# A change to a kernel

A Trainium2 kernel in raw Bass. Each change is traced through the code before it is run; then its result is given, and at the end why.

## The inputs

From the reference program:

~~~python
D_MODEL = 1024
BATCH = 1
SEQ = 1024
DEPTH = 1
ATT_HEAD_DIM = 64
ATT_HEADS_PER_GROUP = 8
ATT_GROUPS = ((128, 1), (512, 4), (2048, 16))
ATT_N_HEADS = ATT_HEADS_PER_GROUP * len(ATT_GROUPS)
ATT_WIDTH = ATT_N_HEADS * ATT_HEAD_DIM
ATT_OUT_WIDTH = ATT_HEADS_PER_GROUP * ATT_HEAD_DIM
ATT_BLOCK = 128
ROPE_THETA = 500000.0
ROPE_DIM = ATT_HEAD_DIM // 4
HGRN_EXPAND = 128
HGRN_HEADS = D_MODEL // HGRN_EXPAND
HGRN_KEY_DIM = HGRN_EXPAND
HGRN_VAL_DIM = D_MODEL // HGRN_HEADS
HGRN_WIDTH = HGRN_HEADS * HGRN_KEY_DIM
HGRN_V_WIDTH = HGRN_HEADS * HGRN_VAL_DIM
HGRN_CHUNK = 64
N_BRANCH = 2
MIX_IN_WIDTH = 3 * ATT_WIDTH + 2 * HGRN_WIDTH + 2 * HGRN_V_WIDTH + N_BRANCH * D_MODEL
D_FF = 2816
PLE_DIM = 256
ALPHA = (2 * DEPTH) ** 0.25
BETA = (8 * DEPTH) ** -0.25
LN_EPS = 1e-5
RMS_EPS = 1e-6
kernel_name = "hybrid_dilated_attn_hgrn2_macaron_deepnorm"
_drawn_inputs = setup_inputs
def setup_inputs(seed: int = 0) -> dict:
    key = jax.random.key(seed)
    ks = jax.random.split(key, 24)
    f32 = jnp.float32
    def nrm(k, shape, scale):
        return jax.random.normal(k, shape, f32) * scale
    def gain(k, shape):
        return 1.0 + 0.05 * jax.random.normal(k, shape, f32)
    def bias(k, shape):
        return 0.02 * jax.random.normal(k, shape, f32)
    x = jax.random.normal(ks[0], (BATCH, SEQ, D_MODEL), f32)
    p = jax.random.normal(ks[1], (DEPTH, BATCH, SEQ, PLE_DIM), f32)
    start = jax.random.randint(ks[2], (BATCH, 1), 0, 4096, dtype=jnp.int32)
    positions = start + jnp.arange(SEQ, dtype=jnp.int32)[None, :]
    return {
        "x": x,
        "p": p,
        "positions": positions,
        "ffn1_w_in": nrm(ks[3], (DEPTH, D_MODEL, 2 * D_FF), D_MODEL ** -0.5),
        "ffn1_w_out": nrm(ks[4], (DEPTH, D_FF, D_MODEL), BETA * D_FF ** -0.5),
        "ln1_g": gain(ks[5], (DEPTH, D_MODEL)),
        "ln1_b": bias(ks[6], (DEPTH, D_MODEL)),
        "w_mix_in": nrm(ks[7], (DEPTH, D_MODEL, MIX_IN_WIDTH), D_MODEL ** -0.5),
        "hgrn_lb_logits": nrm(ks[8], (DEPTH + 1, HGRN_WIDTH), 0.5),
        "hgrn_norm_g": gain(ks[9], (DEPTH, HGRN_V_WIDTH)),
        "w_proj_attn": nrm(ks[10], (DEPTH, ATT_OUT_WIDTH, D_MODEL), ATT_OUT_WIDTH ** -0.5),
        "w_proj_hgrn": nrm(ks[11], (DEPTH, HGRN_V_WIDTH, D_MODEL), HGRN_V_WIDTH ** -0.5),
        "w_mix_out": nrm(ks[12], (DEPTH, D_MODEL, D_MODEL), BETA * D_MODEL ** -0.5),
        "ln2_g": gain(ks[13], (DEPTH, D_MODEL)),
        "ln2_b": bias(ks[14], (DEPTH, D_MODEL)),
        "ffn2_w_in": nrm(ks[15], (DEPTH, D_MODEL, 2 * D_FF), D_MODEL ** -0.5),
        "ffn2_w_out": nrm(ks[16], (DEPTH, D_FF, D_MODEL), BETA * D_FF ** -0.5),
        "ln3_g": gain(ks[17], (DEPTH, D_MODEL)),
        "ln3_b": bias(ks[18], (DEPTH, D_MODEL)),
        "ple_w_proj": nrm(ks[19], (DEPTH, PLE_DIM, D_MODEL), BETA * PLE_DIM ** -0.5),
        "ple_w_gate": nrm(ks[20], (DEPTH, D_MODEL, D_MODEL), D_MODEL ** -0.5),
    }
def setup_inputs(seed=0):
    import zlib
    import numpy as np
    out = dict(_drawn_inputs(seed))
    spreads = {}
    factors = {'hgrn_lb_logits': 6.108, 'hgrn_norm_g': 7.347, 'ln2_b': 2.962, 'ln3_b': 3.028}
    for name, (base, spread) in spreads.items():
        noise = np.random.default_rng([zlib.crc32(name.encode()), seed]).standard_normal(out[name].shape)
        drawn = base * np.exp(spread * noise) if base else spread * noise
        out[name] = __import__('jax').numpy.asarray(drawn.astype(out[name].dtype))
    for name, factor in factors.items():
        out[name] = (out[name] * factor).astype(out[name].dtype)
    return out
~~~

## The kernel

This version passes the check below. Parts that the changes do not touch are left out, as marked.

~~~python
import math
import numpy as np
import concourse.bass as bass
from concourse import mybir
from contextlib import ExitStack
F32 = mybir.dt.float32
F32R = mybir.dt.float32r
I32 = mybir.dt.int32
U8 = mybir.dt.uint8
ACT = mybir.ActivationFunctionType
ALU = mybir.AluOpType
P = 128
SEQ = 1024
DM = 1024
HALF = 512
KT = DM // P
TT = SEQ // P
D_FF = 2816
FT = D_FF // P
FFN_STEPS = FT // 2
ALPHA = 2.0 ** 0.25
LN_EPS = 1e-5
# ... lines 23 to 25 left out
DH = 64
ROPE_DIM = 16
ROPE_THETA = 500000.0
ATT_SCALE = DH ** -0.5
HEADS = 8
# ... lines 31 to 49 left out
SLOTS = 4
FFN_SLOT = [0, 1, 2, 0, 3, 2]
class Step:
    def __init__(self, sem):
        self.sem, self.count = sem, 0
    def after(self, eng, instruction):
        self.count += 1
        instruction.then_inc(self.sem, 1)
        eng.wait_ge(self.sem, self.count)
class Weights:
    def __init__(self, nc, ctx, dram):
        self.dram = dram
        self.raw = ctx.enter_context(nc.sbuf_tensor("w_raw", [P, RAW_SLOTS, DM], F32))
        self.hi = ctx.enter_context(nc.sbuf_tensor("w_hi", [P, SLOTS, DM], F32R))
        self.lo = ctx.enter_context(nc.sbuf_tensor("w_lo", [P, SLOTS, DM], F32R))
        self.raw_ready = [ctx.enter_context(nc.semaphore(f"w_raw_ready{s}")) for s in range(RAW_SLOTS)]
        self.hi_ready = ctx.enter_context(nc.semaphore("w_hi_ready"))
        self.ready = ctx.enter_context(nc.semaphore("w_ready"))
        self.used = ctx.enter_context(nc.semaphore("w_used"))
    def load(self, sp, base, j, i=0, per=0):
        u = base + j + per * i
        sp.wait_ge(self.ready, u + 1)
        sp.dma_start(self.raw[:, j % 2, :], self.dram[u, :, :]).then_inc(self.raw_ready[j % 2], 16)
    def split_hi(self, act, slot, base, j, i=0, per=0, reuse=3):
        u = base + j + per * i
        act.wait_ge(self.raw_ready[j % 2], 16 * (base // 2 + j // 2 + 1) + 8 * per * i)
        act.wait_ge(self.used, u - reuse + 1 + SLOTS)
        act.activation(self.hi[:, slot, :], self.raw[:, j % 2, :], ACT.Copy).then_inc(self.hi_ready, 1)
    def split_lo(self, dve, slot, base, j, i=0, per=0):
        u = base + j + per * i
# ... lines 80 to 85 stand in the diff
    def past_waits(self, eng):
        eng.sem_inc(self.passed[eng.engine], 1)
def product(pe, out, pairs, start=True, stop=True):
    n = len(pairs)
    for x, (s_hi, s_lo, m_hi, m_lo) in enumerate(pairs):
        pe.matmul(out, s_hi, m_hi, start=start and x == 0, stop=False)
# ... lines 92 to 115 stand in the diff
        def sb(n, shape, dt=F32):
            return ctx.enter_context(nc.sbuf_tensor(f"{name}_{n}", shape, dt))
        def sem(n):
            return ctx.enter_context(nc.semaphore(f"{name}_{n}"))
        acc = K.acc
        silu = sb("silu", [P, 2, HALF])
# ... lines 122 to 167 stand in the diff
                    for h in range(2):
                        n = 2 * f + h
                        act.wait_ge(g_mul, 4 * i + n + 3)
                        act.activation(g_hi[:, f, h * HALF:(h + 1) * HALF], g[:, h, :], ACT.Copy).then_inc(g_high, 1)
# ... lines 172 to 175 left out
                W.split_hi(act, FFN_SLOT[4], base, 4, i, 6)
                silus(1)
                W.split_hi(act, FFN_SLOT[5], base, 5, i, 6)
# ... lines 179 to 210 stand in the diff
                        dve.tensor_tensor(g_lo[:, f, h * HALF:(h + 1) * HALF], g[:, h, :],
                                          g_hi[:, f, h * HALF:(h + 1) * HALF].bitcast(F32),
                                          ALU.subtract).then_inc(g_ready, 1)
# ... lines 214 to 216 left out
                W.split_lo(dve, FFN_SLOT[4], base, 4, i, 6)
                W.split_lo(dve, FFN_SLOT[5], base, 5, i, 6)
# ... lines 219 to 239 stand in the diff
                        W.wait(pe, base, j, i, 6)
# ... lines 241 to 345 stand in the diff
JOB_POS = [5, 6, 7, 8, 8, 9, 10, 10]
NEG = -3.0e38
# ... lines 348 to 353 left out
        first = dj // 2 + 4 * P * (dj % 2)
# ... lines 355 to 383 left out
def attention_block(nc, K):
    W, ps, hT_hi, hT_lo, ident = K.W, K.ps, K.hT_hi, K.hT_lo, K.ident
    USE = score_uses()
    N_USE = len(USE)
    base = ATT_BASE
    with ExitStack() as ctx:
        def sb(n, shape, dt=F32):
            return ctx.enter_context(nc.sbuf_tensor(f"att_{n}", shape, dt))
        def sem(n):
            return ctx.enter_context(nc.semaphore(f"att_{n}"))
        qT = [sb(f"qT{s}", [P, SEQ]) for s in range(2)]
        kT = [sb(f"kT{s}", [P, SEQ]) for s in range(2)]
        V = [sb(f"V{s}", [P, JOBS, P]) for s in range(2)]
# ... lines 397 to 418 left out
        pv_done, out_free = sem("pv_done"), sem("out_free")
# ... lines 420 to 423 left out
        MERGE_STEPS = 11
        block = ctx.enter_context(nc.Block())
# ... lines 426 to 732 left out
def hgrn_block(nc, K):
    W, ps, hT_hi, hT_lo, ident = K.W, K.ps, K.hT_hi, K.hT_lo, K.ident
    MAIN, LEVEL, TURN, OUT, MEAN = (0, 1), (2, 3), 4, (5, 6), 7
    with ExitStack() as ctx:
        def sb(n, shape, dt=F32):
            return ctx.enter_context(nc.sbuf_tensor(f"hg_{n}", shape, dt))
        def sem(n):
            return ctx.enter_context(nc.semaphore(f"hg_{n}"))
# ... lines 741 to 752 left out
        norm_g, mean_w, eps = sb("norm_g", [P, HEADS]), sb("mean_w", [P, P]), sb("eps", [P, 1])
        setup, loaded, lb_ready, lb_expd = Step(sem("setup")), sem("loaded"), sem("lb_ready"), sem("lb_expd")
# ... lines 755 to 759 left out
        gated, stored = sem("gated"), sem("stored")
        gate_stored = [sem(f"gate_stored{h}") for h in range(2)]
        block = ctx.enter_context(nc.Block())
# ... lines 763 to 791 left out
            def store(n):
                sp.wait_ge(gated, 2 * n + 2)
                sp.dma_start(K.hgrn_scratch[n, :, :], o[:, :]).then_inc(stored, 16)
# ... lines 795 to 1125 left out
    half = ROPE_DIM // 2
# ... lines 1127 to 1129 left out
        for part, sign in ((0, -1.0), (1, 1.0)):
# ... lines 1131 to 1144 left out
MERGE_STEPS = KT // 2
def merge_block(nc, K):
    W, ps, hT_hi, hT_lo = K.W, K.ps, K.hT_hi, K.hT_lo
    base = MERGE_BASE
    with ExitStack() as ctx:
        def sb(n, shape, dt=F32):
            return ctx.enter_context(nc.sbuf_tensor(f"mg_{n}", shape, dt))
        def sem(n):
            return ctx.enter_context(nc.semaphore(f"mg_{n}"))
        acc = K.acc
# ... lines 1155 to 1157 left out
        in_ready = [sem(f"in_ready{x}") for x in range(2)]
        acc_ready, in_high, in_split = sem("acc_ready"), sem("in_high"), sem("in_split")
        gate_ready = [sem(f"gate_ready{x}") for x in range(2)]
        gate_sig = sem("gate_sig")
# ... lines 1162 to 1167 stand in the diff
                return hT_hi[:, 2 * x:2 * x + 2, :], hT_lo[:, 2 * x:2 * x + 2, :]
            return aT_hi[:, 2 * x - 8:2 * x - 6, :], aT_lo[:, 2 * x - 8:2 * x - 6, :]
        def two_tiles(dram, x):
            return dram[2 * x:2 * x + 2, :, :].rearrange("k p n -> p k n")
        @block.sync
        def _(sp):
            sp.sem_inc(y_read, 4)
            sp.sem_inc(m_sum, 4)
            for x in range(6):
                src = two_tiles(K.hgrn_scratch, x) if x < 4 else two_tiles(K.att_scratch, x - 4)
                if x >= 2:
# ... lines 1179 to 1184 stand in the diff
                    def load_gate(q):
                        sp.wait_ge(*((m_sum, 4 * i + 2 * q + 2) if q < 2 else (y_read, 8 * i + 2 * q + 2)))
                        tile = (KT if q < 2 else 0) + 2 * i + q % 2
# ... lines 1188 to 1200 left out
        def _(act):
# ... lines 1202 to 1204 left out
            with act.Fori(0, MERGE_STEPS // 2) as it:
                for a in range(2):
# ... lines 1207 to 1218 left out
                    for n in range(4):
                        d, h = n // 2, n % 2
                        act.wait_ge(m_sum, 4 * i + n + 5)
# ... lines 1222 to 1234 stand in the diff
                    i = 2 * it + a
# ... lines 1236 to 1242 stand in the diff
                    def merge(d):
                        for h in range(2):
                            n, part = 2 * d + h, slice(h * HALF, (h + 1) * HALF)
                            dve.wait_ge(y_read, 8 * i + n + 9)
                            dve.tensor_tensor(m[:, d, part], m[:, d, part], gate[:, d, part], ALU.add).then_inc(m_sum, 1)
                        for h in range(2):
                            n, part = 2 * d + h, slice(h * HALF, (h + 1) * HALF)
# ... lines 1250 to 1257 left out
                    W.split_lo(dve, 1, base, 5 * a + 4, it, 10)
                    weigh(2)
                    merge(0)
# ... lines 1261 to 1272 stand in the diff
            with pe.Fori(0, MERGE_STEPS // 2) as it:
                for a in range(2):
                    i = 2 * it + a
                    def branch_product(q, stationary, hi, lo, tiles):
                        for h in range(2):
# ... lines 1278 to 1308 stand in the diff
    with ExitStack() as ctx:
        def sb(n, shape, dt=F32):
            return ctx.enter_context(nc.sbuf_tensor(f"ple_{n}", shape, dt))
        def sem(n):
            return ctx.enter_context(nc.semaphore(f"ple_{n}"))
        pT, pT_hi, pT_lo = sb("pT", [P, tiles, SEQ]), sb("pT_hi", [P, tiles, SEQ], F32R), sb("pT_lo", [P, tiles, SEQ], F32R)
        emb, gate = sb("emb", [P, TT, HALF]), sb("gate", [P, TT, HALF])
# ... lines 1316 to 1325 stand in the diff
                t, c = n % TT, n // TT
                sp.wait_ge(summed, n + 1)
                sp.dma_start(out[t, :, c * HALF:(c + 1) * HALF], acc[:, t, c * HALF:(c + 1) * HALF]).then_inc(stored, 16)
            for j in range(6, PLE_UNITS):
                W.load(sp, base, j)
# ... lines 1331 to 1336 stand in the diff
            act.activation(pT_hi[:, :, :], pT[:, :, :], ACT.Copy).then_inc(p_high, 1)
            for c in range(2):
                for x in range(5):
                    j = 5 * c + x + 2
                    if j < PLE_UNITS:
# ... lines 1342 to 1356 stand in the diff
            dve.tensor_tensor(pT_lo[:, :, :], pT[:, :, :], pT_hi[:, :, :].bitcast(F32), ALU.subtract).then_inc(p_split, 1)
            for c in range(2):
                for x in range(5):
                    j = 5 * c + x + 2
                    if j < PLE_UNITS:
                        W.split_lo(dve, j % SLOTS, base, j)
                for t in range(TT):
                    n = TT * c + t
# ... lines 1365 to 1370 stand in the diff
        def _(pe):
            pe.wait_ge(p_split, 1)
            for c in range(2):
                for x in range(5):
# ... lines 1375 to 1377 left out
                    hi, lo = (pT_hi, pT_lo) if x == 0 else (hT_hi, hT_lo)
                    for t in range(TT):
                        if x < 2 and j:
                            pe.wait_ge(read, TT * (2 * c + x - 1) + t + 1)
                        last = product(pe, ps[t][:, :], [
# ... lines 1383 to 1395 stand in the diff
        K.W = Weights(nc, ctx, drams["units"])
        K.ps = [ctx.enter_context(nc.psum_tensor(f"bank{b}", [P, HALF], F32)) for b in range(8)]
        K.hT_hi = ctx.enter_context(nc.sbuf_tensor("hT_hi", [P, KT, SEQ], F32R))
        K.hT_lo = ctx.enter_context(nc.sbuf_tensor("hT_lo", [P, KT, SEQ], F32R))
        K.ident = ctx.enter_context(nc.sbuf_tensor("ident", [P, P], F32))
        K.const_ready = ctx.enter_context(nc.semaphore("const_ready"))
        K.passed = {e.engine: ctx.enter_context(nc.semaphore(f"passed_{n}")) for n, e in (("dve", nc.vector), ("pool", nc.gpsimd))}
        K.ident_dram, K.xT_dram, K.x_dram, K.pT_dram = drams["ident"], drams["xT"], drams["x"], drams["pT"]
        K.ln_cols_dram, K.ln_rows_dram = drams["ln_cols"], drams["ln_rows"]
        K.positions_dram, K.rope_cols_dram = drams["positions"], drams["rope_cols"]
        K.mask2_dram, K.mask3_dram = drams["mask2"], drams["mask3"]
# ... lines 1407 to 1412 stand in the diff
        K.hgrn_scratch = scratch("hgrn_scratch", (HEADS, P, SEQ))
        with nc.sbuf_tensor("acc1", [P, TT, DM], F32) as K.acc:
            ffn_block(nc, K, "ffn1", FFN1_BASE, presplit=0, first=True, ln=0, res_out=K.res_scratch)
        attention_block(nc, K)
        hgrn_block(nc, K)
        with nc.sbuf_tensor("acc2", [P, TT, DM], F32) as K.acc:
# ... lines 1419 to 1424 stand in the diff
    from concourse import mybir as _mybir
    from concourse.bass_utils import run_bass_kernel_spmd as _run
    given = {n: _np.asarray(a) for n, a in inputs.items()}
    def columns(w, first, n=P):
        return w[:, first:first + n].reshape(-1, P, n).transpose(1, 0, 2).reshape(P, -1)
# ... lines 1430 to 1439 left out
        for step in range(FFN_STEPS):
# ... lines 1441 to 1458 left out
        for part in range(4):
# ... lines 1460 to 1496 left out
~~~

## The check

Each version is built for the chip and then run in the instruction-level simulator with its race detector on. The run must end, and the outputs must be finite and agree with the reference within bounds. A version can fail by a data race, a semaphore race, a deadlock, NaN or inf, wrong values, a read of memory that it has not written, or a refusal by the build. The simulator fills memory that was never written with NaN and refuses most reads of bytes that still belong to an earlier tile. The race detector takes semaphore waits and drains, with what follows from them, as order. Queue order serves between TensorE's matmuls and transposes, except in the row-tile case below; on another engine it does not order a compute instruction's write after an earlier compute instruction's read, whatever the distance. It also counts as data races, when nothing orders them, two engines on one PSUM bank and 32-partition quadrant, reads included; two matmuls from different row tiles of one tiling mode into one bank and quadrant; and two Pool instructions in which different Q7 cores both read or both write the same 16 partitions, the cores being counted from each operand's start partition. A wait on an engine's compute instruction covers its earlier compute instructions. Most reads of SBUF or PSUM bytes last written under another tensor's name are refused, padding included.

## Change 1, to the kernel above

~~~diff
--- before.py
+++ after.py
@@ -80,6 +80,8 @@
         dve.wait_ge(self.hi_ready, u + 1)
         dve.tensor_tensor(self.lo[:, slot, :], self.raw[:, j % 2, :], self.hi[:, slot, :].bitcast(F32),
                           ALU.subtract).then_inc(self.ready, 1)
+    def done(self, eng, base, j, i=0, per=0):
+        eng.wait_ge(self.used, base + j + per * i + 1 + SLOTS)
     def wait(self, pe, base, j, i=0, per=0):
         pe.wait_ge(self.ready, base + j + per * i + 1 + RAW_SLOTS)
 class Core:
@@ -92,24 +94,183 @@
         pe.matmul(out, s_hi, m_lo, start=False, stop=False)
         last = pe.matmul(out, s_lo, m_hi, start=False, stop=stop and x == n - 1)
     return last
-def out_product(pe, K, slots, hi, lo, ready, free, done, i):
+def out_product(pe, K, slots, hi, lo, ready, free, done, step):
     W = K.W
     for t in range(0, TT, 2):
         for f in range(2):
             if t in (0, TT // 2):
-                pe.wait_ge(ready, 4 * i + 2 * f + (1 if t == 0 else 2))
+                pe.wait_ge(ready, 4 * step + 2 * f + (1 if t == 0 else 2))
             for tt in (t, t + 1):
                 for c in range(2):
                     bank = K.ps[4 + 2 * (tt % 2) + c][:, :]
                     if f == 0:
-                        pe.wait_ge(free, 16 * i + 2 * tt + c + 1)
+                        pe.wait_ge(free, 16 * step + 2 * tt + c + 1)
                     st_hi, st_lo = (x[:, f, tt * P:(tt + 1) * P] for x in (hi, lo))
                     m_hi, m_lo = (w[:, slots[f], c * HALF:(c + 1) * HALF] for w in (W.hi, W.lo))
                     last = product(pe, bank, [(st_hi, st_lo, m_hi, m_lo)], start=(f == 0), stop=(f == 1))
                     if f == 1:
-                        last.then_inc(done, 1)
-    pe.wait_ge(done, 16 * i + 16)
-    pe.sem_inc(W.used, 2)
+                        if (tt, c) == (TT - 1, 1):
+                            last.then_inc(W.used, 2)
+                        else:
+                            last.then_inc(done, 1)
+def add_out(dve, K, done, free, res_ready, step, unit, factor, L=None):
+    for t in range(TT):
+        for c in range(2):
+            if (t, c) == (TT - 1, 1):
+                K.W.done(dve, *unit)
+            else:
+                dve.wait_ge(done, 15 * step + 2 * t + c + 1)
+            if c == 0:
+                dve.wait_ge(res_ready, t + 1)
+            a = K.acc[:, t, c * HALF:(c + 1) * HALF]
+            dve.scalar_tensor_tensor(a, K.ps[4 + 2 * (t % 2) + c][:, :], factor, a, ALU.mult, ALU.add).then_inc(free, 1)
+        if L is not None:
+            if t >= 1:
+                dve.wait_ge(free, 16 * step + 2 * t + 4)
+                L.statistics(dve, t - 1)
+            if t == 5:
+                L.scales(dve, 0)
+            if t == 4:
+                L.moments(dve, 0)
+    if L is not None:
+        dve.wait_ge(free, 16 * step + 2 * TT + 4)
+        L.statistics(dve, TT - 1)
+        L.moments(dve, 1)
+        L.scales(dve, 1)
+        L.columns(dve)
+class Residual:
+    def __init__(self, nc, ctx, K, name, index, rows=2):
+        self.K, self.index, self.rows = K, index, rows
+        self.scale = 1.0 if index == 2 else ALPHA
+        self.row = None if index is None else ctx.enter_context(nc.sbuf_tensor(f"{name}_res_row", [P, rows, DM], F32))
+        self.ready = ctx.enter_context(nc.semaphore(f"{name}_res_ready"))
+        if index is not None:
+            self.loaded, self.scaled, self.gained = (
+                ctx.enter_context(nc.semaphore(f"{name}_res_{n}")) for n in ("loaded", "scaled", "gained"))
+    def load(self, eng, first, rows):
+        eng.dma_start(self.row[:, 0:rows, :], self.K.ln_rows_dram[self.index, :, first:first + rows, :].broadcast_to([P, rows, DM]))\
+           .then_inc(self.loaded, 16)
+    def loads(self, sp):
+        if self.index is not None and self.rows == 2:
+            self.load(sp, 0, 2)
+    def make(self, pool):
+        acc = self.K.acc
+        if self.index is None:
+            for t in range(TT):
+                pool.tensor_scalar(acc[:, t, :], acc[:, t, :], self.scale, None, ALU.mult).then_inc(self.ready, 1)
+            return
+        for r, op in ((0, ALU.mult), (1, ALU.add)):
+            if r:
+                pool.wait_ge(self.gained, TT)
+            if self.rows == 1:
+                self.load(pool, r, 1)
+            pool.wait_ge(self.loaded, 16 * (r + 1) if self.rows == 1 else 16)
+            row = self.row[:, r % self.rows, :]
+            if self.scale != 1.0:
+                pool.tensor_scalar(row, row, self.scale, None, ALU.mult).then_inc(self.scaled, 1)
+                pool.wait_ge(self.scaled, r + 1)
+            for t in range(TT):
+                pool.tensor_tensor(acc[:, t, :], acc[:, t, :], row, op).then_inc((self.gained, self.ready)[r], 1)
+class LayerNorm:
+    def __init__(self, nc, ctx, K, name, index):
+        def sb(n, shape, dt=F32):
+            return ctx.enter_context(nc.sbuf_tensor(f"{name}_{n}", shape, dt))
+        def sem(n):
+            return ctx.enter_context(nc.semaphore(f"{name}_ln_{n}"))
+        self.K, self.index = K, index
+        self.stats = sb("stats", [P, TT, 2, 6])
+        self.mean_var = sb("mean_var", [P, TT, 2])
+        self.std, self.rstd, self.shift = sb("std", [P, TT]), sb("rstd", [P, TT]), sb("shift", [P, TT])
+        self.eps = sb("eps", [P, 1])
+        self.y = sb("y", [P, 4, HALF])
+        self.cols = sb("cols", [P, 2, KT])
+        self.step = Step(sem("step"))
+        self.loaded, self.var_ready, self.std_ready, self.scale_ready, self.xn_ready = (
+            sem(n) for n in ("loaded", "var_ready", "std_ready", "scale_ready", "xn_ready"))
+        self.turned, self.y_ready, self.high = (sem(n) for n in ("turned", "y_ready", "high"))
+        self.low = sem("low_even"), sem("low_odd")
+        self.stored = sem("stored") if index == 0 else None
+    def loads(self, sp):
+        sp.dma_start(self.cols[:, :, :], self.K.ln_cols_dram[self.index, :, :, :]).then_inc(self.loaded, 16)
+    def store(self, sp, dram):
+        for half in range(2):
+            sp.wait_ge(self.xn_ready, 4 * half + 4)
+            tiles = slice(4 * half, 4 * half + 4)
+            sp.dma_start(dram[:, tiles, :], self.K.acc[:, tiles, :]).then_inc(self.stored, 16)
+        sp.wait_ge(self.stored, 32)
+    def statistics(self, dve, t):
+        if t == 0:
+            dve.memset(self.eps[:, :], LN_EPS)
+        for c in range(2):
+            ins = dve.bn_stats(self.stats[:, t, c, :], self.K.acc[:, t, c * HALF:(c + 1) * HALF])
+        self.step.count += 1
+        ins.then_inc(self.step.sem, 1)
+    def moments(self, dve, half):
+        dve.wait_ge(self.step.sem, self.step.count)
+        for t in range(4 * half, 4 * half + 4):
+            ins = dve.bn_aggr(self.mean_var[:, t, :], self.stats[:, t, :, :].rearrange("p a b -> p (a b)"))
+        ins.then_inc(self.var_ready, 1)
+    def scales(self, dve, half):
+        tiles = slice(4 * half, 4 * half + 4)
+        dve.wait_ge(self.std_ready, half + 1)
+        self.step.after(dve, dve.reciprocal(self.rstd[:, tiles], self.std[:, tiles]))
+        dve.scalar_tensor_tensor(self.shift[:, tiles], self.mean_var[:, tiles, 0], -1.0, self.rstd[:, tiles],
+                                 ALU.mult, ALU.mult).then_inc(self.scale_ready, 1)
+    def part(self, n):
+        return (slice(None), n % KT, slice(n // KT * HALF, (n // KT + 1) * HALF))
+    def low_part(self, eng, n):
+        eng.wait_ge(self.high, n + 1)
+        eng.tensor_tensor(self.K.hT_lo[self.part(n)], self.y[:, n % 4, :], self.K.hT_hi[self.part(n)].bitcast(F32),
+                          ALU.subtract).then_inc(self.low[n % 2], 1)
+    def columns(self, dve):
+        dve.wait_ge(self.loaded, 16)
+        for n in range(2 * KT):
+            if n >= 4:
+                dve.wait_ge(self.low[n % 2], n // 2 - 1)
+            dve.wait_ge(self.turned, n + 1)
+            k = n % KT
+            dve.tensor_scalar(self.y[:, n % 4, :], self.K.ps[k][:, :], self.cols[:, 0, k:k + 1], self.cols[:, 1, k:k + 1],
+                              ALU.mult, ALU.add).then_inc(self.y_ready, 1)
+            if n % 2 == 0 and n:
+                dve.wait_ge(self.y_ready, n)
+                self.low_part(dve, n - 1)
+        dve.wait_ge(self.y_ready, 2 * KT)
+        self.low_part(dve, 2 * KT - 1)
+    def gpsimd(self, pool):
+        for n in range(0, 2 * KT, 2):
+            pool.wait_ge(self.y_ready, n + 1)
+            self.low_part(pool, n)
+    def scalar(self, act):
+        K = self.K
+        def rows(half):
+            tiles = slice(4 * half, 4 * half + 4)
+            act.wait_ge(self.var_ready, half + 1)
+            act.activation(self.std[:, tiles], self.mean_var[:, tiles, 1], ACT.Sqrt, bias=self.eps[:, :]).then_inc(self.std_ready, 1)
+            act.wait_ge(self.scale_ready, half + 1)
+            for t in range(4 * half, 4 * half + 4):
+                act.activation(K.acc[:, t, :], K.acc[:, t, :], ACT.Identity, bias=self.shift[:, t:t + 1],
+                               scale=self.rstd[:, t:t + 1]).then_inc(self.xn_ready, 1)
+        def highs():
+            for n in range(2 * KT):
+                act.wait_ge(self.y_ready, n + 1)
+                act.activation(K.hT_hi[self.part(n)], self.y[:, n % 4, :], ACT.Copy).then_inc(self.high, 1)
+        rows(0)
+        rows(1)
+        highs()
+    def tensor(self, pe, free, end):
+        K = self.K
+        pe.wait_ge(K.const_ready, 16)
+        for n in range(2 * KT):
+            half, k = n // KT, n % KT
+            if k == 0:
+                pe.wait_ge(self.xn_ready, 4 * half + 4)
+            if n == 4:
+                pe.wait_ge(free, end)
+            if half:
+                pe.wait_ge(self.y_ready, k + 1)
+            for t in range(4 * half, 4 * half + 4):
+                last = pe.transpose(K.ps[k][:, (t % 4) * P:(t % 4 + 1) * P], K.acc[:, t, k * P:(k + 1) * P], K.ident[:, :])
+            last.then_inc(self.turned, 1)
 def ffn_block(nc, K, name, base, presplit, first, ln, res_out=None):
     W, ps, hT_hi, hT_lo, ident = K.W, K.ps, K.hT_hi, K.hT_lo, K.ident
     with ExitStack() as ctx:
@@ -122,46 +283,65 @@
         g = sb("g", [P, 2, HALF])
         g_hi = sb("g_hi", [P, 2, SEQ], F32R)
         g_lo = sb("g_lo", [P, 2, SEQ], F32R)
-        stage = sb("stage", [P, 2, SEQ]) if first else None
         a_done, u_done, out_done = sem("a_done"), sem("u_done"), sem("out_done")
         a_silu, g_mul, g_high, g_ready, out_free = sem("a_silu"), sem("g_mul"), sem("g_high"), sem("g_ready"), sem("out_free")
-        in_ready = [sem(f"in_ready{s}") for s in range(2)]
-        acc_ready, x_high, x_ready = sem("acc_ready"), sem("x_high"), sem("x_ready")
-        L = LayerNorm(nc, ctx, K, name, ln, res_out)
+        if first:
+            in_ready = [sem(f"in_ready{s}") for s in range(4)]
+            acc_ready, x_high, x_ready = sem("acc_ready"), sem("x_high"), sem("x_ready")
+        R = Residual(nc, ctx, K, name, None if first else ln - 1)
+        L = LayerNorm(nc, ctx, K, name, ln)
+        side = K.ffn_side[name](nc, ctx, K)
         block = ctx.enter_context(nc.Block())
+        def staged(x):
+            return slice(None), slice(x % 2 * 4, x % 2 * 4 + 4), slice(x // 2 * HALF, (x // 2 + 1) * HALF)
+        def steps(eng, body):
+            with eng.Fori(0, FFN_STEPS - 1) as i:
+                body(i, False)
+            body(FFN_STEPS - 1, True)
         @block.sync
         def _(sp):
             if first:
+                def load_x(x):
+                    _, tiles, tokens = staged(x)
+                    sp.dma_start(acc[staged(x)], K.xT_dram[tiles, :, tokens].rearrange("k p n -> p k n")).then_inc(in_ready[x], 16)
+                W.load(sp, base, 0)
+                load_x(0)
+                load_x(1)
+                W.load(sp, base, 1)
+                load_x(2)
+                load_x(3)
                 sp.dma_start(ident[:, :], K.ident_dram).then_inc(K.const_ready, 16)
-                for k in range(KT):
-                    if k >= 2:
-                        sp.wait_ge(x_ready, k - 1)
-                    sp.dma_start(stage[:, k % 2, :], K.xT_dram[k, :, :]).then_inc(in_ready[k % 2], 16)
-                    if k < 2:
-                        W.load(sp, base, k)
-                sp.dma_start(acc[:, :, :], K.x_dram).then_inc(acc_ready, 16)
+            R.loads(sp)
             L.loads(sp)
+            side.loads(sp)
             with sp.Fori(0, FFN_STEPS) as i:
                 for j in range(6):
                     W.load(sp, base + 2, j, i, 6)
-            L.stores(sp)
+            if res_out is not None:
+                L.store(sp, res_out)
         @block.scalar
         def _(act):
             if first:
-                for k in range(KT):
-                    act.wait_ge(in_ready[k % 2], 16 * (k // 2 + 1))
-                    act.activation(hT_hi[:, k, :], stage[:, k % 2, :], ACT.Copy).then_inc(x_high, 1)
-                    if k == 1:
-                        W.split_hi(act, 0, base, 0)
-                    if k == 2:
+                W.split_hi(act, 0, base, 0)
+                for x in range(4):
+                    act.wait_ge(in_ready[x], 16)
+                    act.activation(hT_hi[staged(x)], acc[staged(x)], ACT.Copy).then_inc(x_high, 1)
+                    if x == 1:
                         W.split_hi(act, 1, base, 1)
+                act.wait_ge(x_ready, 4)
+                act.dma_start(acc[:, :, :], K.x_dram).then_inc(acc_ready, 16)
             elif presplit == 1:
                 W.split_hi(act, 1, base, 1)
-            with act.Fori(0, FFN_STEPS) as i:
+            def body(i, last):
+                if last:
+                    side.scalar(act)
                 def silus(f):
                     for h in range(2):
                         n = 2 * f + h
-                        act.wait_ge(a_done, 4 * i + n + 1)
+                        if h == 0:
+                            act.wait_ge(a_done, 2 * i + f + 1)
+                        else:
+                            W.done(act, base, 2 * f, i, 6)
                         act.wait_ge(g_mul, 4 * i + n + 1)
                         act.activation(silu[:, h, :], ps[h][:, :], ACT.Silu).then_inc(a_silu, 1)
                 def highs(f):
@@ -179,32 +359,39 @@
                 highs(1)
                 W.split_hi(act, 0, base, 6, i, 6)
                 W.split_hi(act, 1, base, 7, i, 6, reuse=4)
+            steps(act, body)
             L.scalar(act)
+        @block.gpsimd
+        def _(pool):
+            if first:
+                pool.wait_ge(acc_ready, 16)
+            R.make(pool)
+            side.gpsimd(pool)
+            L.gpsimd(pool)
         @block.vector
         def _(dve):
             if first:
                 dve.sem_inc(W.ready, RAW_SLOTS)
-                for k in range(KT):
-                    dve.wait_ge(x_high, k + 1)
-                    dve.tensor_tensor(hT_lo[:, k, :], stage[:, k % 2, :], hT_hi[:, k, :].bitcast(F32),
+                W.split_lo(dve, 0, base, 0)
+                for x in range(4):
+                    dve.wait_ge(x_high, x + 1)
+                    dve.tensor_tensor(hT_lo[staged(x)], acc[staged(x)], hT_hi[staged(x)].bitcast(F32),
                                       ALU.subtract).then_inc(x_ready, 1)
-                    if k == 1:
-                        W.split_lo(dve, 0, base, 0)
-                    if k == 2:
+                    if x == 1:
                         W.split_lo(dve, 1, base, 1)
-                dve.wait_ge(acc_ready, 16)
-                for t in range(TT):
-                    dve.tensor_scalar(acc[:, t, :], acc[:, t, :], ALPHA, None, ALU.mult).then_inc(acc_ready, 1)
-                dve.wait_ge(acc_ready, 16 + TT)
             elif presplit == 1:
                 W.split_lo(dve, 1, base, 1)
+            side.vector(dve)
             dve.sem_inc(g_mul, 2)
             dve.sem_inc(out_free, 4)
-            with dve.Fori(0, FFN_STEPS) as i:
+            def body(i, last):
                 def gates(f):
                     for h in range(2):
                         n = 2 * f + h
-                        dve.wait_ge(u_done, 4 * i + n + 1)
+                        if h == 0:
+                            dve.wait_ge(u_done, 2 * i + f + 1)
+                        else:
+                            W.done(dve, base, 2 * f + 1, i, 6)
                         dve.wait_ge(a_silu, 4 * i + n + 3)
                         dve.tensor_tensor(g[:, h, :], silu[:, h, :], ps[2 + h][:, :], ALU.mult).then_inc(g_mul, 1)
                         dve.wait_ge(g_high, 4 * i + n + 1)
@@ -219,21 +406,14 @@
                 gates(1)
                 W.split_lo(dve, 0, base, 6, i, 6)
                 W.split_lo(dve, 1, base, 7, i, 6)
-                for t in range(TT):
-                    for c in range(2):
-                        dve.wait_ge(out_done, 16 * i + 2 * t + c + 1)
-                        a = acc[:, t, c * HALF:(c + 1) * HALF]
-                        dve.scalar_tensor_tensor(a, ps[4 + 2 * (t % 2) + c][:, :], 0.5, a,
-                                                 ALU.mult, ALU.add).then_inc(out_free, 1)
-            dve.wait_ge(out_free, 16 * FFN_STEPS + 4)
-            L.vector(dve)
+                add_out(dve, K, out_done, out_free, R.ready, i, (base, 5, i, 6), 0.5, L if last else None)
+            steps(dve, body)
         @block.tensor
         def _(pe):
             if first:
                 pe.sem_inc(W.used, SLOTS)
-                pe.wait_ge(x_ready, KT)
             pe.sem_inc(a_silu, 2)
-            with pe.Fori(0, FFN_STEPS) as i:
+            def body(i, last):
                 for f in range(2):
                     for kind in range(2):
                         j = 2 * f + kind
@@ -241,105 +421,25 @@
                         s = FFN_SLOT[j]
                         for h in range(2):
                             n = 2 * f + h
+                            if first and j == 0:
+                                pe.wait_ge(x_ready, 2 * h + 2)
                             pe.wait_ge((a_silu, g_mul)[kind], 4 * i + n + 1)
-                            last = product(pe, ps[2 * kind + h][:, :], [
+                            ins = product(pe, ps[2 * kind + h][:, :], [
                                 (W.hi[:, s, k * P:(k + 1) * P], W.lo[:, s, k * P:(k + 1) * P],
                                  hT_hi[:, k, h * HALF:(h + 1) * HALF], hT_lo[:, k, h * HALF:(h + 1) * HALF])
                                 for k in range(KT)])
-                            last.then_inc((a_done, u_done)[kind], 1)
-                        pe.wait_ge((a_done, u_done)[kind], 4 * i + 2 * f + 2)
-                        pe.sem_inc(W.used, 1)
+                            ins.then_inc(W.used if h else (a_done, u_done)[kind], 1)
                 W.wait(pe, base, 4, i, 6)
                 W.wait(pe, base, 5, i, 6)
                 out_product(pe, K, FFN_SLOT[4:], g_hi, g_lo, g_ready, out_free, out_done, i)
-            L.tensor(pe)
-class LayerNorm:
-    def __init__(self, nc, ctx, K, name, index, res_out):
-        def sb(n, shape, dt=F32):
-            return ctx.enter_context(nc.sbuf_tensor(f"{name}_{n}", shape, dt))
-        def sem(n):
-            return ctx.enter_context(nc.semaphore(f"{name}_ln_{n}"))
-        self.K, self.index, self.res_out = K, index, res_out
-        self.scale = ALPHA if index < 2 else 1.0
-        self.stats = sb("stats", [P, TT, 2, 6])
-        self.mean_var = sb("mean_var", [P, TT, 2])
-        self.std = sb("std", [P, TT])
-        self.rstd = sb("rstd", [P, TT])
-        self.eps = sb("eps", [P, 1])
-        self.xn = sb("xn", [P, 4, DM])
-        self.y = sb("y", [P, 2, HALF])
-        self.cols = sb("cols", [P, 2, KT])
-        self.rows = sb("rows", [P, 2, DM])
-        self.step = Step(sem("step"))
-        self.loaded, self.var_ready, self.std_ready, self.xn_ready = sem("loaded"), sem("var_ready"), sem("std_ready"), sem("xn_ready")
-        self.turned, self.y_ready, self.high, self.res_ready, self.stored = sem("turned"), sem("y_ready"), sem("high"), sem("res_ready"), sem("stored")
+            steps(pe, body)
+            L.tensor(pe, out_free, 16 * FFN_STEPS + 4)
+class NoSide:
+    def __init__(self, nc, ctx, K):
+        pass
     def loads(self, sp):
-        sp.dma_start(self.cols[:, :, :], self.K.ln_cols_dram[self.index, :, :, :]).then_inc(self.loaded, 16)
-        sp.dma_start(self.rows[:, :, :], self.K.ln_rows_dram[self.index, :, :, :].broadcast_to([P, 2, DM])).then_inc(self.loaded, 16)
-    def stores(self, sp):
-        if self.res_out is not None:
-            sp.wait_ge(self.res_ready, TT)
-            sp.dma_start(self.res_out, self.K.acc[:, :, :]).then_inc(self.stored, 16)
-            sp.wait_ge(self.stored, 16)
-    def vector(self, dve):
-        acc, step, K = self.K.acc, self.step, self.K
-        dve.memset(self.eps[:, :], LN_EPS)
-        for half in range(2):
-            tiles = range(4 * half, 4 * half + 4)
-            for t in tiles:
-                for c in range(2):
-                    ins = dve.bn_stats(self.stats[:, t, c, :], acc[:, t, c * HALF:(c + 1) * HALF])
-            step.after(dve, ins)
-            for t in tiles:
-                ins = dve.bn_aggr(self.mean_var[:, t, :], self.stats[:, t, :, :].rearrange("p a b -> p (a b)"))
-            ins.then_inc(self.var_ready, 1)
-        for half in range(2):
-            dve.wait_ge(self.std_ready, half + 1)
-            tiles = range(4 * half, 4 * half + 4)
-            step.after(dve, dve.reciprocal(self.rstd[:, 4 * half:4 * half + 4], self.std[:, 4 * half:4 * half + 4]))
-            if half == 1:
-                dve.wait_ge(self.turned, KT)
-            for t in tiles:
-                dve.tensor_scalar(self.xn[:, t % 4, :], acc[:, t, :], self.mean_var[:, t, 0:1], self.rstd[:, t:t + 1],
-                                  ALU.subtract, ALU.mult).then_inc(self.xn_ready, 1)
-            dve.wait_ge(self.loaded, 32)
-            for k in range(KT):
-                n = KT * half + k
-                if n >= 2:
-                    dve.wait_ge(self.high, n - 1)
-                dve.wait_ge(self.turned, n + 1)
-                dve.tensor_scalar(self.y[:, n % 2, :], K.ps[k][:, :], self.cols[:, 0, k:k + 1], self.cols[:, 1, k:k + 1],
-                                  ALU.mult, ALU.add).then_inc(self.y_ready, 1)
-                dve.wait_ge(self.high, n + 1)
-                part = slice(half * HALF, (half + 1) * HALF)
-                dve.tensor_tensor(K.hT_lo[:, k, part], self.y[:, n % 2, :], K.hT_hi[:, k, part].bitcast(F32), ALU.subtract)
-            for t in tiles:
-                step.after(dve, dve.scalar_tensor_tensor(acc[:, t, :], self.xn[:, t % 4, :], self.scale, self.rows[:, 0, :],
-                                                         ALU.mult, ALU.mult))
-                dve.scalar_tensor_tensor(acc[:, t, :], self.rows[:, 1, :], self.scale, acc[:, t, :],
-                                         ALU.mult, ALU.add).then_inc(self.res_ready, 1)
-        dve.wait_ge(self.res_ready, TT)
-    def scalar(self, act):
-        K = self.K
-        for half in range(2):
-            act.wait_ge(self.var_ready, half + 1)
-            tiles = slice(4 * half, 4 * half + 4)
-            act.activation(self.std[:, tiles], self.mean_var[:, tiles, 1], ACT.Sqrt, bias=self.eps[:, :]).then_inc(self.std_ready, 1)
-        for n in range(2 * KT):
-            act.wait_ge(self.y_ready, n + 1)
-            half, k = n // KT, n % KT
-            act.activation(K.hT_hi[:, k, half * HALF:(half + 1) * HALF], self.y[:, n % 2, :], ACT.Copy).then_inc(self.high, 1)
-    def tensor(self, pe):
-        K = self.K
-        pe.wait_ge(K.const_ready, 16)
-        for half in range(2):
-            pe.wait_ge(self.xn_ready, 4 * half + 4)
-            for k in range(KT):
-                if half:
-                    pe.wait_ge(self.y_ready, k + 1)
-                for t in range(4):
-                    last = pe.transpose(K.ps[k][:, t * P:(t + 1) * P], self.xn[:, t, k * P:(k + 1) * P], K.ident[:, :])
-                last.then_inc(self.turned, 1)
+        pass
+    scalar = vector = gpsimd = loads
 JOBS = 8
 MAIN_BANKS, SCORE_BANKS, TURN_BANK, OUT_BANKS = (0, 1, 2), (3, 4), 5, (6, 7)
 POSITIONS = 24
@@ -1162,6 +1262,7 @@
         y_done, y_read = sem("y_done"), sem("y_read")
         m_sum, m_high, m_ready = sem("m_sum"), sem("m_high"), sem("m_ready")
         out_done, out_free = sem("out_done"), sem("out_free")
+        R = Residual(nc, ctx, K, "mg", 0, rows=1)
         block = ctx.enter_context(nc.Block())
         def branch(x):
             if x < 4:
@@ -1179,6 +1280,7 @@
                     sp.wait_ge(in_split, x - 1)
                 sp.dma_start((m, gate)[x % 2][:, :, :], src).then_inc(in_ready[x % 2], 16)
             sp.dma_start(acc[:, :, :], K.res_scratch).then_inc(acc_ready, 16)
+            R.loads(sp)
             with sp.Fori(0, MERGE_STEPS // 2) as it:
                 for a in range(2):
                     i = 2 * it + a
@@ -1222,13 +1324,16 @@
                         part = slice(h * HALF, (h + 1) * HALF)
                         act.activation(m_hi[:, d, part], m[:, d, part], ACT.Copy).then_inc(m_high, 1)
                     W.split_hi(act, 0, base, 5 * a + 5, it, 10)
+        @block.gpsimd
+        def _(pool):
+            pool.wait_ge(acc_ready, 16)
+            R.make(pool)
         @block.vector
         def _(dve):
             for x in range(6):
                 dve.wait_ge(in_high, x + 1)
                 hi, lo = branch(x)
                 dve.tensor_tensor(lo, (m, gate)[x % 2][:, :, :], hi.bitcast(F32), ALU.subtract).then_inc(in_split, 1)
-            dve.wait_ge(acc_ready, 16)
             dve.sem_inc(out_free, 4)
             with dve.Fori(0, MERGE_STEPS // 2) as it:
                 for a in range(2):
@@ -1236,7 +1341,10 @@
                     def weigh(q):
                         for h in range(2):
                             part = slice(h * HALF, (h + 1) * HALF)
-                            dve.wait_ge(y_done, 8 * i + 2 * q + h + 1)
+                            if h and q != 2:
+                                W.done(dve, base, 5 * a + min(q, 2), it, 10)
+                            else:
+                                dve.wait_ge(y_done, 5 * i + (1, 2, 3, 5)[q] + h)
                             dve.wait_ge(gate_sig, 4 * i + q + 1)
                             g = gate[:, q % 2, part]
                             dve.tensor_tensor(m[:, q, part] if q < 2 else g, g, ps[2 * (q % 2) + h][:, :], ALU.mult).then_inc(y_read, 1)
@@ -1261,12 +1369,7 @@
                     weigh(3)
                     merge(1)
                     W.split_lo(dve, 0, base, 5 * a + 5, it, 10)
-                    for n in range(2 * TT):
-                        t, c = n // 2, n % 2
-                        dve.wait_ge(out_done, 16 * i + n + 1)
-                        part = acc[:, t, c * HALF:(c + 1) * HALF]
-                        dve.tensor_tensor(part, ps[4 + 2 * (t % 2) + c][:, :], part, ALU.add).then_inc(out_free, 1)
-            dve.wait_ge(out_free, 16 * MERGE_STEPS + 4)
+                    add_out(dve, K, out_done, out_free, R.ready, i, (base, 5 * a + 4, it, 10), 1.0)
         @block.tensor
         def _(pe):
             pe.wait_ge(in_split, 4)
@@ -1278,31 +1381,40 @@
                             part = slice(h * HALF, (h + 1) * HALF)
                             pe.wait_ge(y_read, 8 * i + 2 * q + h + 1)
                             product(pe, ps[2 * (q % 2) + h][:, :], [
-                                (*stationary(k), hi[:, k, part], lo[:, k, part]) for k in range(tiles)]).then_inc(y_done, 1)
+                                (*stationary(k), hi[:, k, part], lo[:, k, part]) for k in range(tiles)])\
+                                .then_inc(W.used if h and q != 2 else y_done, 1)
                     def columns(slot, first=0):
                         return lambda k: (W.hi[:, slot, first + k * P:first + (k + 1) * P], W.lo[:, slot, first + k * P:first + (k + 1) * P])
                     for q in range(2):
                         W.wait(pe, base, 5 * a + q, it, 10)
                         branch_product(q, columns(MERGE_SLOT[q]), hT_hi, hT_lo, KT)
-                        pe.wait_ge(y_done, 8 * i + 2 * q + 2)
-                        pe.sem_inc(W.used, 1)
                     W.wait(pe, base, 5 * a + 2, it, 10)
                     if a == 0:
                         pe.wait_ge(in_split, 6)
                     for q in (2, 3):
                         branch_product(q, columns(MERGE_SLOT[2], (q - 2) * PAIRS * P), aT_hi, aT_lo, PAIRS)
-                    pe.wait_ge(y_done, 8 * i + 8)
-                    pe.sem_inc(W.used, 1)
                     W.wait(pe, base, 5 * a + 3, it, 10)
                     W.wait(pe, base, 5 * a + 4, it, 10)
                     out_product(pe, K, MERGE_SLOT[3:], m_hi, m_lo, m_ready, out_free, out_done, i)
     with ExitStack() as ctx:
-        L = LayerNorm(nc, ctx, K, "ln2", 1, None)
+        L = LayerNorm(nc, ctx, K, "ln2", 1)
         block = ctx.enter_context(nc.Block())
         block.sync(L.loads)
         block.scalar(L.scalar)
-        block.vector(L.vector)
-        block.tensor(L.tensor)
+        block.gpsimd(L.gpsimd)
+        @block.vector
+        def _(dve):
+            for half in range(2):
+                for t in range(4 * half, 4 * half + 4):
+                    L.statistics(dve, t)
+                L.moments(dve, half)
+                if half:
+                    L.scales(dve, 0)
+            L.scales(dve, 1)
+            L.columns(dve)
+        @block.tensor
+        def _(pe):
+            L.tensor(pe, L.xn_ready, 1)
 def ple_block(nc, K, out):
     W, ps, hT_hi, hT_lo, acc = K.W, K.ps, K.hT_hi, K.hT_lo, K.acc
     base, tiles = PLE_BASE, PLE_DIM // P
@@ -1316,10 +1428,12 @@
         p_in, p_high, p_split = sem("p_in"), sem("p_high"), sem("p_split")
         done, read = sem("done"), sem("read")
         scaled, summed, stored = sem("scaled"), sem("summed"), sem("stored")
+        R = Residual(nc, ctx, K, "ple", 2)
         block = ctx.enter_context(nc.Block())
         @block.sync
         def _(sp):
             sp.dma_start(pT[:, :, :], K.pT_dram.rearrange("k p n -> p k n")).then_inc(p_in, 16)
+            R.loads(sp)
             for j in range(2, 6):
                 W.load(sp, base, j)
             def store(n):
@@ -1331,6 +1445,11 @@
             for n in range(2 * TT):
                 store(n)
             sp.wait_ge(stored, 16 * 2 * TT)
+        def bank_done(eng, c, x, t):
+            if t == TT - 1:
+                W.done(eng, base, 5 * c + x)
+            else:
+                eng.wait_ge(done, (TT - 1) * (2 * c + (x == 4)) + t + 1)
         @block.scalar
         def _(act):
             act.wait_ge(p_in, 16)
@@ -1342,15 +1461,16 @@
                         W.split_hi(act, j % SLOTS, base, j, reuse=4)
                     if x == 0:
                         for t in range(TT):
-                            act.wait_ge(done, 16 * c + t + 1)
+                            bank_done(act, c, 0, t)
                             if c:
                                 act.wait_ge(scaled, t + 1)
                             act.activation(emb[:, t, :], ps[t][:, :], ACT.Copy).then_inc(read, 1)
                 for t in range(TT):
-                    act.wait_ge(done, 16 * c + TT + t + 1)
+                    bank_done(act, c, 4, t)
                     if c:
                         act.wait_ge(summed, t + 1)
                     act.activation(gate[:, t, :], ps[t][:, :], ACT.Sigmoid).then_inc(read, 1)
+        block.gpsimd(R.make)
         @block.vector
         def _(dve):
             dve.wait_ge(p_high, 1)
@@ -1365,6 +1485,7 @@
                     dve.wait_ge(read, 16 * c + TT + t + 1)
                     dve.tensor_tensor(gate[:, t, :], gate[:, t, :], emb[:, t, :], ALU.mult).then_inc(scaled, 1)
                     dve.wait_ge(scaled, n + 1)
+                    dve.wait_ge(R.ready, t + 1)
                     part = acc[:, t, c * HALF:(c + 1) * HALF]
                     dve.tensor_tensor(part, part, gate[:, t, :], ALU.add).then_inc(summed, 1)
         @block.tensor
@@ -1383,13 +1504,10 @@
                             (hi[:, k, t * P:(t + 1) * P], lo[:, k, t * P:(t + 1) * P],
                              W.hi[:, s, (k % 2) * HALF:(k % 2 + 1) * HALF], W.lo[:, s, (k % 2) * HALF:(k % 2 + 1) * HALF])
                             for k in ((0, 1) if x == 0 else (2 * x - 2, 2 * x - 1))], start=(x < 2), stop=(x in (0, 4)))
-                        if x in (0, 4):
+                        if t == TT - 1:
+                            last.then_inc(W.used, 1)
+                        elif x in (0, 4):
                             last.then_inc(done, 1)
-                        elif t == TT - 1:
-                            last.then_inc(W.used, 1)
-                    if x in (0, 4):
-                        pe.wait_ge(done, TT * (2 * c + (x == 4)) + TT)
-                        pe.sem_inc(W.used, 1)
 def decoder_layer(nc, drams, out):
     with ExitStack() as ctx:
         K = Core()
@@ -1407,6 +1525,7 @@
         K.level_masks_dram, K.lb_logits_dram, K.norm_g_dram = drams["level_masks"], drams["lb_logits"], drams["norm_g"]
         def scratch(name, shape):
             return nc.dram_tensor(name, shape, F32, kind="Internal").ap()
+        K.ffn_side = {"ffn1": NoSide, "ffn2": NoSide}
         K.res_scratch = scratch("res_scratch", (P, TT, DM))
         K.gates_scratch = scratch("gates_scratch", (2 * KT, P, SEQ))
         K.att_scratch = scratch("att_scratch", (PAIRS, P, SEQ))
@@ -1419,6 +1538,7 @@
             merge_block(nc, K)
             ffn_block(nc, K, "ffn2", FFN2_BASE, presplit=1, first=False, ln=2)
             ple_block(nc, K, out)
+        print("SEMS", len(nc.free_semaphores), len(nc.released_uncleared_semaphores))
 def kernel(**inputs):
     import numpy as _np
     import concourse.bacc as _bacc
~~~

### Trace

1. Hunks in order.
   - `Weights.done`: waits on `used`.
   - `out_product`: 15 incs of `done` per step plus `then_inc(W.used, 2)` on the last matmul.
   - `add_out`: new DVE accumulation over banks 4-7, with LayerNorm statistics interleaved.
   - `Residual`: Pool scales `acc` in place; new `row` buffer and sems `ready`, `loaded`, `scaled`, `gained`.
   - `LayerNorm`: normalises `acc` in place on ACT; `y` has 4 slots; low parts are shared by DVE and Pool (`low_even`, `low_odd`).
   - `ffn_block`: x is staged in `acc`, the last trip is peeled, `a_done`/`u_done` count h=0 only, Pool block added, `NoSide` added.
   - `merge_block`: `y_done` gives 5 per step, Pool residual, trailing `out_free` wait removed.
   - LN2 block: rewritten.
   - `ple_block`: `bank_done`, `R.ready`.
   - `decoder_layer`: `ffn_side`, a print.

2. `W.used` in the FFN. It starts at 4. In step i, units j=0..3 add one each on the h=1 product and the out product adds 2, so the step ends at base+6i+6+4. `W.done(dve, base, 5, i, 6)` needs base+6i+10, which is exact. `silus(f)` at h=1 needs base+6i+2f+5, reached by the kind-0 h=1 product. `gates(f)` needs base+6i+2f+6, reached by kind 1. `a_done` at h=0 needs 2i+f+1: 1, 2 on the first trip, 21, 22 on trip 10. All agree. The removed `pe.wait_ge` plus `sem_inc` pairs are replaced by incs on the matmuls themselves, which fire on completion, and matmuls complete in order.

3. Can a `split_hi` wait be met too early? Unit j=6 needs base+6i+8, so four units are done and slot 0 (j=3) is free; j=7 with reuse=4 needs the same; j=8 needs base+6i+10. No wait in the FFN's steps needs the skipped middle value. Is an increment of 2 legal on a matmul? The Trainium skill speaks of compute semaphores going up by 1, and gives no refusal for 2. This stays a residual build risk.

4. `done` values. The f=1 order is tt, c, so `done` is 15·step+2tt+c+1 up to 15 at (7,0); the last pair uses `W.done`. `add_out` waits on the same numbers. `free` starts at 4 and gains 16 per step; PE's 16·step+2tt+c+1 demands the read four positions earlier, which is the same bank. DVE re-reading `acc` a step later is ordered through PE's `free` wait and `done`.

5. First-block staging. `staged(0)`, `staged(1)` are k 0-3, 4-7 of tokens 0-511; 2 and 3 are tokens 512-1023. PE waits `x_ready` 2 for h=0 and 4 for h=1. ACT issues the `x_dram` load after `x_ready` 4, by which DVE has read all staging bytes after ACT's casts. Pool waits `acc_ready` 16, and `add_out` waits `R.ready` t+1. Weights: SP's loads of units 0 and 1 need `ready` 1 and 2, given by `sem_inc(W.ready, RAW_SLOTS)`. No cycle appears.

6. Statistics in the peeled trip. At t the wait is `free` ≥ 16·10+2t+4, exactly tile t-1 finished; the final one is 180. At t=4, `statistics(3)` makes the step count 4 and `moments(0)` waits 4. At t=5, `scales(0)` waits `std_ready` 1. Could ACT be stuck? Its last split needs used base+68, after j=3, and DVE issues `split_lo` 6 and 7 before `add_out`; ACT then reaches `rows(0)`. It does not deadlock. `self.eps` is written before `var_ready`.

7. In-place ACT writes to `acc` tiles 0-3 follow `scale_ready` 1, after every `bn_stats` of those tiles; DVE is on tiles 5-7. PE transposes into banks 0-3 after `xn_ready` 4, which covers the SiLU reads by ACT and, through `var_ready`, the gate reads by DVE. Banks 4-7 wait for `free` 180 at `n == 4`. No bank conflict.

8. `y` ring. Writing n requires `low[n%2]` ≥ n//2-1: n=4 needs even 1 (part 0), n=5 odd 1 (part 1, issued at n=2), n=7 odd 2 (part 3, issued at n=4), n=15 odd 6 (part 11). Each low part waits `high`, so ACT's read is covered too. Pool serves evens 0..14, DVE odds 1..15. `hT_lo` writes follow `turned`, hence PE's last products. Pool touches SBUF only, on all 128 partitions from 0.

9. Residual arithmetic. `acc` now holds xn; merge uses index 0, FFN2 index 1, both with ALPHA; PLE uses index 2 with 1.0. This equals the old gain-and-bias form. With `rows=1`, the second row load follows `gained` 8, and `loaded` goes 16, 32. `scaled` orders row before use; `gained` orders multiply before add. `shift` = -mean·rstd matches Identity with scale rstd. `store` sends xn to `res_scratch` after `xn_ready` 4 and 8, and ends at `stored` 32.

10. Merge counts. `y_done` incs: q0h0, q1h0, q2h0, q2h1, q3h0 = 5; the tuple `(1, 2, 3, 5)` plus h matches. `used` gains 1+1+1+2 = 5, and `W.done` on 5a+4 gives 5a+5+4. PLE: `done` rises 7 per x in (0,4), `used` 1 per x; `bank_done` agrees at t=6 and t=7.

11. Merge space per partition. hT 65536, weights 40960, ident 512, `acc` 32768 give 139776. Taking `m` and `gate` at 16384, their splits 16384, aT 32768 gives 205312; `row` 4096 makes 209408 against about 212,800, leaving about 3,400. The merge tile declarations are left out; these sizes follow from their uses. FFN loses `stage`, `xn` and `rows`. PLE sums near 200.5 KiB.

12. Removed ends: merge's `out_free` wait, and no closing wait on the last `low` parts of DVE and Pool. Does the next block read before they land? LN2 `bn_stats` reads `acc`, and later blocks read `hT_lo`. This rests on the end of `nc.Block()` draining the engines; its code is not printed. Without that drain, it would be a data race. The semaphore total is likewise not printed, and the print only reports it.

13. Weighing. Every traced count closes exactly. The riskiest new access is ACT's in-place write of `acc` beside `add_out`, closed by `act.wait_ge(self.scale_ready, half + 1)`. Remaining risk lies in block ends, the inc of 2, and semaphore supply. The forecast is a pass.

Verdict before the run: it passes the check (chance of passing: 77 in 100).

### Result

The version passed the check.

## Why change 1 passed

A near version failed with a semaphore race:

~~~text
SemaphoreRace: DVE (I-641) waits for semaphore $136 ffn1_ln_low >= 1, which can be met by Pool (I-327) (incremented it to 1) and also by DVE (I-637) (incremented it to 2): on hardware the wait may pass after either.
~~~

From that version to this one (the hunks that bear on the fault; 10 others are left out):

~~~diff
--- before.py
+++ after.py
@@ -178,6 +188,7 @@
         self.loaded, self.var_ready, self.std_ready, self.scale_ready, self.xn_ready = (
             sem(n) for n in ("loaded", "var_ready", "std_ready", "scale_ready", "xn_ready"))
-        self.turned, self.y_ready, self.high, self.low = (sem(n) for n in ("turned", "y_ready", "high", "low"))
-        self.stored = sem("stored")
+        self.turned, self.y_ready, self.high = (sem(n) for n in ("turned", "y_ready", "high"))
+        self.low = sem("low_even"), sem("low_odd")
+        self.stored = sem("stored") if index == 0 else None
     def loads(self, sp):
         sp.dma_start(self.cols[:, :, :], self.K.ln_cols_dram[self.index, :, :, :]).then_inc(self.loaded, 16)
@@ -211,10 +222,10 @@
         eng.wait_ge(self.high, n + 1)
         eng.tensor_tensor(self.K.hT_lo[self.part(n)], self.y[:, n % 4, :], self.K.hT_hi[self.part(n)].bitcast(F32),
-                          ALU.subtract).then_inc(self.low, 1)
+                          ALU.subtract).then_inc(self.low[n % 2], 1)
     def columns(self, dve):
         dve.wait_ge(self.loaded, 16)
         for n in range(2 * KT):
             if n >= 4:
-                dve.wait_ge(self.low, n - 3)
+                dve.wait_ge(self.low[n % 2], n // 2 - 1)
             dve.wait_ge(self.turned, n + 1)
             k = n % KT
~~~

The tightest place is the four-slot ring `y`, whose low parts two engines produce. `columns` may overwrite slot n % 4 only after the part four positions back is finished.

This version keeps one counter per producer: `self.low = sem("low_even"), sem("low_odd")`. Pool's loop `range(0, 2 * KT, 2)` raises only the even one, and DVE raises only the odd one. `dve.wait_ge(self.low[n % 2], n // 2 - 1)` then names one part: n=4 needs even 1 (part 0), n=15 needs odd 6 (part 11).

The near version had a single `low` and waited for `n - 3`. At n=4 that is `ffn1_ln_low >= 1`. By then Pool's part 0 and DVE's part 1, issued at n=2, were both outstanding. The message shows exactly this: Pool (I-327) brings it to 1 and DVE (I-637) to 2, and DVE (I-641) may pass after either. If part 1 lands first, slot 0 is rewritten while Pool may still read it (not run).

The deciding rule comes from the message: an increment that a wait does not count, and that could meet the wait in place of one that it counts, must be ordered after the wait or after the increments that it counts. The overview page adds that engines run in parallel and synchronise only through semaphores.

On a chip. No chip run of this version is shown, and a pass in the simulator leaves that open.

The trace in hindsight. The forecast was right. Step 8 decided it: it recounts n=4, 5, 7 and 15 and records that Pool serves evens and DVE odds, so each counter has one producer. It never asks the semaphore-race question aloud, and step 13 names ACT's in-place write of `acc` as riskiest instead.

The counts 180 for `out_free`, 15 per step for `done`, 5 for `y_done` and about 3,400 bytes spare recount correctly.

Steps 11 and 12 rest on left-out merge declarations and on unseen block ends. The pass settles for the checker the doubts about the increment of 2, semaphore supply, space and block ends.

To carry over. When work on a ring is divided between two engines, check for each semaphore value waited for that every increment the wait does not count is ordered after the wait or after the increments it counts, and that this value names the part whose slot is being reused.
